# A change to a kernel

A Trainium2 kernel in Tile for eight cores. Each change is traced through the code before it is run; then its result is given, and at the end why.

## The inputs

From the reference program:

~~~python
D_MODEL = 1024
BATCH = 1
SEQ = 256
DEPTH = 2
CHUNK = 64
Q_BLOCK = 128
A_HEADS = 8
A_HEAD_DIM = 64
IDX_HEADS = 4
IDX_DIM = 64
TOPK_MAX = 256
B_HEADS = 4
B_HEAD_DIM = 64
C_HEADS = 8
C_HEAD_DIM = 64
REL_BUCKETS = 32
REL_MAX_DIST = 128
D_FF = 2816
N_EXPERTS = 8
TOP_K_EXPERTS = 2
D_FF_EXPERT = 3584
EPS = 1e-6
SUBLN_EPS = 1e-5
A_WIDTH = A_HEADS * A_HEAD_DIM
B_WIDTH = B_HEADS * 2 * B_HEAD_DIM
C_WIDTH = C_HEADS * C_HEAD_DIM
BRANCH_WIDTHS = (A_WIDTH, B_WIDTH, C_WIDTH)
MIX_WIDTH = A_WIDTH + B_WIDTH + C_WIDTH
N_BRANCHES = 3
IN_SIZES = (A_WIDTH, A_WIDTH, A_WIDTH,
            IDX_HEADS * IDX_DIM, IDX_DIM, IDX_HEADS,
            B_WIDTH, B_WIDTH, B_WIDTH,
            C_WIDTH, C_WIDTH, C_WIDTH,
            N_BRANCHES * D_MODEL)
IN_WIDTH = sum(IN_SIZES)
N_DENSE = (DEPTH + 1) // 2
N_MOE = DEPTH // 2
kernel_name = "hybrid_dsa_diff_stickbreak_moe_block"
_drawn_inputs = setup_float32
def setup_float32(seed: int = 0) -> dict:
    key = jax.random.key(0)
    ks = jax.random.split(key, 24)
    nrm = jax.random.normal
    f32 = jnp.float32
    w_br = jnp.concatenate(
        [nrm(ks[7 + j], (DEPTH, w, D_MODEL), f32) * w ** -0.5 for j, w in enumerate(BRANCH_WIDTHS)],
        axis=1)
    return {
        "x": nrm(ks[0], (BATCH, SEQ, D_MODEL), f32),
        "c": nrm(ks[1], (BATCH, D_MODEL), f32),
        "w_ada": nrm(ks[2], (DEPTH, D_MODEL, 6 * D_MODEL), f32) * 0.5 * D_MODEL ** -0.5,
        "b_ada": nrm(ks[3], (DEPTH, 6 * D_MODEL), f32) * 0.02,
        "norm1_g": 1.0 + 0.02 * nrm(ks[4], (DEPTH, D_MODEL), f32),
        "norm2_g": 1.0 + 0.02 * nrm(ks[5], (DEPTH, D_MODEL), f32),
        "w_in": nrm(ks[6], (DEPTH, D_MODEL, IN_WIDTH), f32) * D_MODEL ** -0.5,
        "w_br": w_br,
        "w_out": nrm(ks[10], (DEPTH, D_MODEL, D_MODEL), f32) * D_MODEL ** -0.5,
        "rel_bias": nrm(ks[11], (REL_BUCKETS, A_HEADS + B_HEADS), f32) * 0.5,
        "lam_params": nrm(ks[12], (DEPTH, 4, B_HEAD_DIM), f32) * 0.1,
        "subln_g": 1.0 + 0.02 * nrm(ks[13], (DEPTH, 2 * B_HEAD_DIM), f32),
        "ffn_w1": nrm(ks[14], (N_DENSE, D_MODEL, D_FF), f32) * D_MODEL ** -0.5,
        "ffn_w3": nrm(ks[15], (N_DENSE, D_MODEL, D_FF), f32) * D_MODEL ** -0.5,
        "ffn_w2": nrm(ks[16], (N_DENSE, D_FF, D_MODEL), f32) * D_FF ** -0.5,
        "router_w": nrm(ks[17], (N_MOE, D_MODEL, N_EXPERTS), f32) * D_MODEL ** -0.5,
        "router_b": nrm(ks[18], (N_MOE, N_EXPERTS), f32) * 0.01,
        "moe_w1": nrm(ks[19], (N_MOE, N_EXPERTS, D_MODEL, D_FF_EXPERT), f32) * D_MODEL ** -0.5,
        "moe_w3": nrm(ks[20], (N_MOE, N_EXPERTS, D_MODEL, D_FF_EXPERT), f32) * D_MODEL ** -0.5,
        "moe_w2": nrm(ks[21], (N_MOE, N_EXPERTS, D_FF_EXPERT, D_MODEL), f32) * D_FF_EXPERT ** -0.5,
        "final_g": 1.0 + 0.02 * nrm(ks[22], (D_MODEL,), f32),
    }
def setup_float32(seed=0):
    import zlib
    import numpy as np
    out = dict(_drawn_inputs(seed))
    spreads = {}
    factors = {'norm1_g': 4.492,
     'norm2_g': 2.927,
     'lam_params': 3.734,
     'subln_g': 7.828,
     'router_b': 23.502,
     'final_g': 7.994}
    for name, (base, spread) in spreads.items():
        noise = np.random.default_rng([zlib.crc32(name.encode()), seed]).standard_normal(out[name].shape)
        drawn = base * np.exp(spread * noise) if base else spread * noise
        out[name] = __import__('jax').numpy.asarray(drawn.astype(out[name].dtype))
    for name, factor in factors.items():
        out[name] = (out[name] * factor).astype(out[name].dtype)
    return out
def setup_inputs():
    return {k: jnp.asarray(v).astype(jnp.bfloat16) for k, v in setup_float32(0).items()}
~~~

## The kernel

This version passes the check below. Parts that the changes do not touch are left out, as marked.

~~~python
import math
import numpy as np
import ml_dtypes
import concourse.bass as bass
from concourse import mybir
from concourse.kernels.custom_comms.mesh import (
    tile_mesh_allgather_device,
    tile_mesh_alltoall_device,
)
DBG = None
ALL = [list(range(8))]
AX = ("core_a", "core_b", "hbm")
BF = mybir.dt.bfloat16
F16 = mybir.dt.float16
F32 = mybir.dt.float32
ACT = mybir.ActivationFunctionType
OP = mybir.AluOpType
X = mybir.AxisListType.X
NEG = -1.0e30
TAKEN = -3.0e38
AHEAD = 3
BUCKETS = [(15, -256, -91), (14, -90, -64), (13, -63, -46), (12, -45, -32), (11, -31, -23), (10, -22, -16),
# ... lines 23 to 26 left out
QI, KI, WI, KA = (0, 0), (0, 256), (0, 320), (0, 324)
QCB, KCB, V0 = (2, 0), (2, 128), (2, 256)
def input_shard_spec():
    return {
        "ffn_w1": (None, None, AX),
        "ffn_w3": (None, None, AX),
        "ffn_w2": (None, AX, None),
        "moe_w1": (None, AX, None, None),
        "moe_w3": (None, AX, None, None),
        "moe_w2": (None, AX, None, None),
        "x": (None, AX, None),
        "w_ada": (None, None, AX),
        "b_ada": (None, AX),
    }
def _consts():
    bf = ml_dtypes.bfloat16
    c = {}
    onehot = np.zeros((32, 512), np.float32)
    for b, lo, hi in BUCKETS:
        onehot[b, lo + 256:hi + 257] = 1
    i = np.arange(128)
    ident = np.eye(128, dtype=np.float32)
    anti = ident[::-1].copy()
    anti32 = np.zeros((128, 128), np.float32)
    for b in range(4):
        anti32[32 * b:32 * b + 32, 32 * b:32 * b + 32] = np.eye(32)[::-1]
    key = np.arange(256)
    cm0 = np.where(i[:, None] < key[None, :], 0.0, NEG)
    cm1 = np.where(i[:, None] < i[None, :], 0.0, NEG)
    c["pack"] = np.concatenate([ident, anti, anti32, cm0, cm1], 1).astype(bf)
    bm = np.zeros((128, 2, 256), np.float32)
    for h in range(2):
        q = h * 128 + (127 - i)
        bm[:, h] = np.where(key[None, :] // 64 <= q[:, None] // 64, 0.0, NEG)
    c["onehot"] = onehot.astype(bf)
    tri = np.where(i[:, None] >= i[None, :], -1.0, 0.0)
    rep = (i[:, None] % 32 == i[None, :] % 32).astype(np.float32)
    h1 = (i[:, None] // 32 == np.arange(4)[None, :]).astype(np.float32)
    f32 = np.concatenate([ident, tri, -np.ones((128, 128)), rep, h1], 1).astype(np.float32)
    c["blob"] = np.concatenate([c.pop("pack").view(np.uint16), bm.reshape(128, 512).astype(bf).view(np.uint16),
                                np.ascontiguousarray(f32).view(np.uint16)], 1).view(bf)
    lim = np.zeros((8, 258), np.float32)
    for r in range(8):
        lim[r, :256] = np.where(key < 64 * (r // 2 + 1), 0.0, NEG)
        lim[r, 256 + r % 2] = 1.0
    c["lim"] = lim.astype(np.float32)
    return c
def kernel(tc, ins, outs):
    nc = tc.nc
    out = outs[0]
    V, S, T, G = nc.vector, nc.scalar, nc.tensor, nc.gpsimd
    cst = {k: nc.inline_tensor(v, name="cst_" + k) for k, v in _consts().items()}
    pid = nc.sync.partition_id()
    head = pid // 2
    spid = nc.scalar.partition_id()
    shalf = spid % 2
    def dump(name, ap, core_shape=None):
        if DBG is None:
            return
        t = nc.dram_tensor("dbg_" + name, list(ap.shape), ap.dtype)
        nc.scalar.dma_start(out=t[:], in_=ap)
        DBG[name] = "dbg_" + name
    import contextlib
    with contextlib.ExitStack() as es:
        one = es.enter_context(tc.sbuf_pool(name="one", bufs=1))
        mw = es.enter_context(tc.sbuf_pool(name="mw", bufs=14))
        wk = es.enter_context(tc.sbuf_pool(name="wk", bufs=1))
        ps = es.enter_context(tc.psum_pool(name="ps", bufs=3))
        pt = es.enter_context(tc.psum_pool(name="pt", bufs=5))
        dr = es.enter_context(tc.tile_pool(name="dr", bufs=1, space=bass.MemoryType.DRAM))
        def psum(name):
            return ps.tile([128, 512], F32, tag="ps", name=name)
        def psa(name):
            return pt.tile([128, 512], F32, tag="pt", name=name)
        blob = one.tile([128, 2312], BF, name="blob")
        pack, bmask, cf = blob[:, 0:768], blob[:, 768:1280], blob[:, 1280:2312].bitcast(F32)
        vec = one.tile([54, 128], BF, name="vec")
        crow = one.tile([8, 128], BF, name="crow")
        xrow = one.tile([32, 1024], BF, name="xrow")
        lim = one.tile([128, 258], F32, name="lim")
        onehot = one.tile([32, 512], BF, name="onehot")
        relb = one.tile([32, 12], BF, name="relb")
        nc.scalar.dma_start(out=crow[:], in_=ins["c"][0].rearrange("(k m) -> k m", m=128))
        nc.sync.dma_start(out=blob[:, 0:128], in_=cst["blob"][:, 0:128])
        warm = one.tile([128, 1], F32, name="warm")
# ... lines 112 to 119 left out
        nc.scalar.dma_start(out=blob[:, 128:2312], in_=cst["blob"][:, 128:2312])
        nc.scalar.dma_start(out=relb[:], in_=ins["rel_bias"][:, :])
        nc.scalar.dma_start(out=onehot[:], in_=cst["onehot"][:, :])
        nc.scalar.dma_start(out=lim[:], in_=cst["lim"][bass.ds(spid, 1), :].to_broadcast([128, 258]))
        def logexp():
            tc.keep_in_program_order(S.preload_act_table_set("natural_log_exp_and_others"))
        ada, win, wx = [None, None], [None, None], [None, None]
        def slot(name, a, b):
            return mw.tile([128, a, b], BF, tag="mw", name=name)
        bulk = []
        SYNC = mybir.DependencyInfo(mybir.DependencyClass.Sync, mybir.DependencyReason.DATA)
        def load(dst, src):
            d = nc.sync.dma_start(out=dst, in_=src)
            if len(bulk) >= AHEAD:
                tc.add_manual_dep(d.ins, bulk[-AHEAD].ins.name, SYNC, reason="bulk loads leave the rings to the exchanges")
            bulk.append(d)
        def load_k(dst, src, parts=1):
            n = 8 // parts
            for q in range(parts):
                load(dst[:, q * n:q * n + n, :], src[:, q * n:q * n + n, :])
        def load_ada(l):
            src = ins["w_ada"][l].rearrange("(k p) n -> p k n", p=128)
            ada[l] = (slot(f"ada{l}_0", 8, 512), slot(f"ada{l}_1", 8, 256))
            load_k(ada[l][0], src[:, :, 0:512], 4)
            load_k(ada[l][1], src[:, :, 512:768], 2)
        def load_in(l):
            src = ins["w_in"][l].rearrange("(k p) n -> p k n", p=128)
            w = win[l] = [slot(f"win{l}_{i}", 8, 512) for i in range(3)] + [slot(f"win{l}_3", 8, 384)]
            for ti, dst, off, n, idx in ((0, 0, 1536, 324, None), (0, 324, 512, 128, head), (1, 0, 0, 512, None),
                                         (2, 256, 1024, 64, pid), (2, 320, 4420, 64, pid), (2, 384, 2884, 128, head),
                                         (2, 0, 3396, 64, pid), (2, 64, 1860, 64, pid), (2, 128, 3908, 64, pid), (2, 192, 2372, 64, pid),
                                         (3, 0, 4932, 384, pid)):
                s = src[:, :, off:off + n] if idx is None else src[:, :, bass.ds(idx * n + off, n)]
                load_k(w[ti][:, :, dst:dst + n], s, 4 if n > 128 else n // 64)
        def load_br(l):
            t = [slot(f"wb{l}_{j}", 4, 1024) for j in range(3)]
            o = [slot(f"wo{l}_{j}", 4, 1024) for j in range(2)]
            wx[l] = (t, o)
            for dst, src in zip((t[2], t[1], t[0], o[0], o[1]), (ins["w_br"][l, 1024:], ins["w_br"][l, 512:1024], ins["w_br"][l, 0:512],
                                                                 ins["w_out"][l, 0:512], ins["w_out"][l, 512:])):
                for q in range(4):
                    load(dst[:, q, :], src[128 * q:128 * q + 128, :])
# ... lines 162 to 173 left out
        wr = one.tile([128, 8, 8], BF, name="wr")
        nc.sync.dma_start(out=wr[:], in_=ins["router_w"][0].rearrange("(k p) e -> p k e", p=128))
        br = one.tile([32, 8], BF, name="br")
        nc.sync.dma_start(out=br[:], in_=ins["router_b"][:, :].to_broadcast([32, 8]))
        lamp = one.tile([128, 2, 256], BF, name="lamp")
# ... lines 179 to 181 left out
        moe_src = {n: ins[n][0, 0] for n in ("moe_w1", "moe_w3", "moe_w2")}
        def load_moe(n, i):
            if n == "moe_w2":
                t = slot(f"{n}_{i}", 4, 1024)
                for q in range(4):
                    load(t[:, q, :], moe_src[n][(4 * i + q) * 128:(4 * i + q + 1) * 128, :])
                return t
            t = slot(f"{n}_{i}", 8, 512)
            src = moe_src[n][:, i * 512:(i + 1) * 512].rearrange("(k p) n -> p k n", p=128)
            for q in range(4):
                load(t[:, 2 * q:2 * q + 2, :], src[:, 2 * q:2 * q + 2, :])
            return t
        moe1 = [(load_moe("moe_w1", i), load_moe("moe_w3", i)) for i in range(7)]
        moe2 = [load_moe("moe_w2", i) for i in range(7)]
        ident, anti, anti32 = pack[:, 0:128], pack[:, 128:256], pack[:, 256:384]
        cm0, cm1 = pack[:, 384:640], pack[:, 640:768]
        identf, tri, mones = cf[:, 0:128], cf[:, 128:256], cf[:, 256:384]
        rep, h1hot = cf[:, 384:512], cf[:, 512:516]
        eps6 = one.tile([128, 1], F32, name="eps6")
        G.memset(eps6[:], 1e-6)
        eps5 = one.tile([128, 1], F32, name="eps5")
        G.memset(eps5[:], 1e-5)
        cps = ps.tile([128, 8], BF, tag="ps", name="cpsum")
        T.transpose(cps[:], crow[:], ident[0:8, 0:8])
        sc_c = one.tile([128, 8, 2], BF, name="sc_c")
        csil = one.tile([128, 8], F32, name="csil")
# ... lines 208 to 211 left out
        vps = ps.tile([128, 54], BF, tag="ps", name="vps")
        T.transpose(vps[:], vec[:], ident[0:54, 0:54])
        vt = one.tile([128, 54], F32, name="vt")
        V.tensor_copy(vt[:], vps[:])
        n1g = [vt[:, 12:20], vt[:, 20:28]]
        n2g = [vt[:, 28:36], vt[:, 36:44]]
        fg = vt[:, 44:52]
        sub = [vt[:, 52:53], vt[:, 53:54]]
        def ada_mm(l):
            p = psum("ada")
            mine = one.tile([128, 6], F32, name=f"mine{l}")
# ... lines 223 to 232 left out
        modt = [one.tile([128, 8, 6], F32, name=f"mod{l}") for l in range(2)]
        mod = {}
        xt = one.tile([128, 8, 32], F32, name="xt")
        xps = ps.tile([128, 8, 32], BF, tag="ps", name="xps")
# ... lines 237 to 241 left out
        fsb = one.tile([12, 512], BF, name="fsb")
        V.tensor_copy(fsb[:], fps[0:12, :])
        fdr = dr.tile([12, 512], BF, name="fdr")
        nc.scalar.dma_start(out=fdr[:], in_=fsb[:])
        biasA = one.tile([128, 2, 256], BF, name="biasA")
        biasB = one.tile([128, 2, 256], BF, name="biasB")
        def skew(dst, row, start, n):
            src = fdr[bass.ds(row, 1), bass.ds(start, 256)]
            nc.scalar.dma_start(out=dst, in_=bass.AP(src.tensor, src.offset, [[1, n], [1, 256]]))
        for hh in range(8):
# ... lines 252 to 256 left out
        for l in range(2):
            pr = wk.tile([128, 2, 64], F32, name="lpr")
            V.tensor_tensor(pr[:], lamp[:, l, :].rearrange("p (a b d) -> p a b d", a=2, b=2)[:, :, 0, :],
                            lamp[:, l, :].rearrange("p (a b d) -> p a b d", a=2, b=2)[:, :, 1, :], OP.mult)
            sm = wk.tile([128, 2], F32, name="lsm")
            V.tensor_reduce(sm[:], pr[:], axis=X, op=OP.add)
            S.activation(sm[:], sm[:], ACT.Exp)
            t = one.tile([128, 1], F32, name=f"nlam{l}")
# ... lines 265 to 268 left out
        qbd = one.tile([128, 4, 128], F32, name="qbd")
        G.memset(qbd[:], 0.0)
        def bc(ap8):
            return ap8.unsqueeze(2).to_broadcast([128, 8, 32])
        def rms():
            sq = wk.tile([128, 8, 32], F32, tag="y0", name="sq")
            V.tensor_tensor(sq[:], xt[:], xt[:], OP.mult)
            sqs = wk.tile([128, 32], F32, name="sqs")
            V.tensor_reduce(sqs[:], sq[:].rearrange("p k t -> p t k"), axis=X, op=OP.add)
            sp = psum("sp")
            T.matmul(sp[:, 0:32], lhsT=mones, rhs=sqs[:], start=True, stop=True)
            r = wk.tile([128, 32], F32, name="rstd")
            S.activation(r[:], sp[:, 0:32], ACT.Ln, scale=-1.0 / 1024, bias=eps6[:])
            S.activation(r[:], r[:], ACT.Exp, scale=-0.5)
            return r[:].unsqueeze(1).to_broadcast([128, 8, 32])
        @contextlib.contextmanager
        def exchange(*tiles):
            with tc.collective(replica_groups=ALL, shared_outs=[t[:] for t in tiles], sems=len(tiles)) as cc:
                sems = iter(cc.sems)
                def send(tile_, src, pattern=None, dst=None):
                    sem = next(sems)
                    kw = {"repeat": pattern} if pattern else {"rearrange": "R P S F -> S P R F"}
                    inc = cc.remote_dma_broadcast_einops(tile_[:] if dst is None else dst, src, remote_sem=sem, **kw)
                    cc.wait_inc(sem, inc, acquire=[tile_[:]])
                yield send
        def pair(parts, x):
            V.tensor_copy(parts[0], x)
            if len(parts) == 2:
                V.tensor_tensor(parts[1], x, parts[0], OP.subtract)
        def norm_mod(gain, scl, shf, name, npr=2):
            a = wk.tile([128, 8], F32, name="again")
            V.scalar_tensor_tensor(a[:], scl, 1.0, gain, OP.add, OP.mult)
            r = rms()
            h = wk.tile([128, 8, 32], F32, name="hown")
            V.tensor_tensor(h[:], xt[:], bc(a[:]), OP.mult)
            V.tensor_tensor(h[:], h[:], r, OP.mult)
            hb = [wk.tile([128, 8, 32], F16, name=f"hb{i}") for i in range(npr)]
            hg = [wk.tile([128, 8, 256], F16, name=f"hg{i}") for i in range(npr)]
            with exchange(*hg) as send:
                for i in range(npr):
                    if i == 0:
                        V.tensor_tensor(hb[0][:], h[:], bc(shf), OP.add)
                        V.tensor_tensor(h[:], h[:], bc(shf), OP.add)
                    else:
                        V.tensor_tensor(hb[1][:], h[:], hb[0][:], OP.subtract)
                    send(hg[i], hb[i][:], "R p k t -> S p k R t", hg[i][:].rearrange("p k (r t) -> p k r t", r=8))
            return h, hb, hg
        def reduce_add(pw, gate):
            rv = wk.tile([128, 8, 256], BF, tag="x1", name="rv")
            tile_mesh_alltoall_device(tc, rv[:], pw[:].rearrange("p s k t -> p s (k t)"), replica_groups=ALL)
            rp = psum("rp")
            for r in range(8):
                T.matmul(rp[:, 0:256], lhsT=ident, rhs=rv[:, r, :], start=r == 0, stop=r == 7)
            d = wk.tile([128, 8, 32], F32, tag="y1", name="dx")
            V.tensor_tensor(d[:], rp[:, 0:256].rearrange("p (k t) -> p k t", t=32), bc(gate), OP.mult)
            V.tensor_tensor(xt[:], xt[:], d[:], OP.add)
        def acc(out_, lhs, rhs, seq):
            for i, x in enumerate(seq):
                T.matmul(out_, lhsT=lhs(*x), rhs=rhs(*x), start=i == 0, stop=i == len(seq) - 1)
        def mixer(l):
            w = win[l]
            h, hb, hg = norm_mod(n1g[l], mod[6 * l + 1], mod[6 * l], f"n1{l}")
            dump(f"h{l}", h[:])
            KP = [(pr, k) for pr in range(2) for k in range(8)]
            NO = 2 if l == 0 else 1
            def proj(p, c, n, seq=KP):
                acc(p, lambda pr, k: w[c[0]][:, k, c[1]:c[1] + n], lambda pr, k: hg[pr][:, k, :], seq)
            p = psum("qi")
            for i in range(4):
                acc(p[0:64, i * 32:(i + 1) * 32], lambda pr, k: w[0][:, k, 64 * i:64 * i + 64], lambda pr, k: hb[pr][:, k, :], KP)
            acc(p[0:32, 128:132], lambda pr, k: hb[pr][:, k, :], lambda pr, k: w[0][:, k, 320:324], KP)
            qi = wk.tile([64, 128], F32, name="qi")
            V.tensor_copy(qi[:], p[0:64, 0:128])
            wit = wk.tile([32, 4], F32, name="wit")
            V.tensor_copy(wit[:], p[0:32, 128:132])
            T.matmul(p[:, 132:136], lhsT=rep[0:32, :], rhs=wit[:], start=True, stop=True)
            wi4 = wk.tile([128, 4], F32, name="wi4")
            wi = wk.tile([128, 1], F32, name="wi")
# ... lines 347 to 355 left out
            kag = wk.tile([128, 8, 128], F32, tag="x0", name="kag")
            vag = wk.tile([128, 2, 8, 64], F32, tag="x1", name="vag")
            crv = wk.tile([128, 8, 32], F32, name="crv")
            brv = wk.tile([128, 8, 32], F32, name="brv")
            grv = wk.tile([128, 8, 3, 32], F32, tag="x3", name="grv")
            gates = grv[:].rearrange("p r f t -> p (r f) t")
            with exchange(kag, vag, grv, crv, brv, *([modt[1]] if l == 0 else [])) as send:
                pk = psum("ki")
                proj(pk[0:64, 0:256], KI, 64)
                ki = wk.tile([64, 256], F32, name="ki")
# ... lines 366 to 368 left out
                kas = wk.tile([128, 128], F32, name="kas")
# ... lines 370 to 373 left out
                rw = wk.tile([128, 256], F32, tag="y0", name="rw")
                V.tensor_scalar(rw[:], pd[:, 0:256], 0.0, wi[:], OP.max, OP.mult)
                pv = psum("v")
                def proj_v(a):
                    acc(pv[:, a * 256:(a + 1) * 256], lambda pr, k: hg[pr][:, k, a * 128:(a + 1) * 128], lambda pr, k: w[2][:, k, 256:512], KP)
                proj_v(0)
                p = psum("score")
                T.matmul(p[:, 0:256], lhsT=rep, rhs=rw[:], start=True, stop=True)
                sc = wk.tile([128, 256], F32, tag="y1", name="sc")
                V.tensor_tensor(sc[:], p[:, 0:256], lim[:, 0:256], OP.add)
                m8 = wk.tile([128, 8], F32, name="m8")
# ... lines 385 to 387 left out
                mk = wk.tile([128, 256], BF, name="mk")
# ... lines 389 to 391 left out
                vas = wk.tile([128, 2, 64], F32, name="vas")
                S.copy(vas[:], pv3[:, :, 0:64])
                send(vag, vas[:], "R p b d -> S p b R d")
                kcb = wk.tile([128, 256], F32, name="kcb")
                qcb = wk.tile([128, 256], F32, name="qcb")
# ... lines 397 to 402 left out
                vc = wk.tile([128, 2, 2, 64], F32, name="vc")
                vb = wk.tile([128, 2, 128], F32, name="vb")
# ... lines 405 to 409 left out
                sp = wk.tile([128, 384], F32, tag="x7", name="sp")
                spl = wk.tile([128, 384], F32, tag="x8", name="spl")
# ... lines 412 to 419 left out
                BLK = ((1, 0, 256), (0, 256, 128))
# ... lines 421 to 423 left out
                nmB = wk.tile([128, 2], F32, name="nmB")
                smB = wk.tile([128, 2], F32, name="smB")
                eB = wk.tile([128, 384], F32, name="eB")
                for i, (a, c, n) in enumerate(BLK):
                    V.tensor_reduce(nmB[:, i:i + 1], sb[:, c:c + n], axis=X, op=OP.max, negate=True)
                GP = KP[0:8 * NO]
                gt = wk.tile([128, 8, 3, 32], F32, tag="x2", name="gt")
# ... lines 431 to 446 left out
                nm = wk.tile([128, 2], F32, name="nmA")
# ... lines 448 to 452 left out
                wc = wk.tile([128, 384], F32, name="wc")
                for i, (a, c, n) in enumerate(BLK):
                    S.activation(eB[:, c:c + n], sb[:, c:c + n], ACT.Exp, bias=nmB[:, i:i + 1], accum_out=smB[:, i:i + 1])
                e = wk.tile([128, 2, 256], F32, tag="x5", name="eA")
                sm = wk.tile([128, 2], F32, name="smA")
# ... lines 458 to 476 left out
                pTb = wk.tile([128, 384], F32, name="pTb")
                V.tensor_copy(pTb[:], tpB[:, 0:384])
                tpA = psa("tpA")
                pTa = wk.tile([128, 2, 2, 128], F32, name="pTa")
# ... lines 481 to 488 left out
                cs = wk.tile([128, 8, 32], F32, tag="y2", name="cs")
# ... lines 490 to 495 left out
                bs = wk.tile([128, 8, 32], F32, name="bs")
# ... lines 497 to 508 left out
                oah = [wk.tile([128, 4, 32], F16, name=f"oa{i}") for i in range(NO)]
# ... lines 510 to 513 left out
            och = [wk.tile([128, 4, 32], F16, name=f"oc{i}") for i in range(NO)]
# ... lines 515 to 517 left out
            obr = wk.tile([128, 4, 32], F32, name="obr")
            V.tensor_tensor(obr[:], brv[:, 0::2, :], brv[:, 1::2, :], OP.add)
            osq = wk.tile([128, 4, 32], F32, name="osq")
# ... lines 521 to 527 left out
            obh = [wk.tile([128, 4, 32], F16, name=f"ob{i}") for i in range(NO)]
            pair([o[:] for o in obh], obr[:])
            if DBG is not None:
                for nm_, t_ in (("oa", oah), ("ob", obh), ("oc", och)):
                    f = wk.tile([128, 4, 32], F32, name="dbgo")
                    V.tensor_tensor(f[:], t_[0][:], t_[NO - 1][:], OP.add)
                    dump(f"{nm_}{l}", f[:])
            mm = wk.tile([128, 3, 8, 32], F32, tag="x6", name="mm")
            CP = [(pr, c) for pr in range(NO) for c in range(4)]
# ... lines 537 to 543 left out
            mp = wk.tile([128, 8, NO, 32], F16, name="mp")
# ... lines 545 to 553 left out
            d = wk.tile([128, 8, 32], F32, tag="y1", name="dx")
# ... lines 555 to 558 left out
            d = wk.tile([128, 8, 32], F32, tag="y2", name="dx")
            V.tensor_tensor(d[:], p4[:, :, 0, :], bc(mod[6 * l + 2]), OP.mult)
            V.tensor_tensor(xt[:], xt[:], d[:], OP.add)
            dump(f"xa{l}", xt[:])
        mine = ada_mm(0)
        with exchange(modt[0]) as send:
            send(modt[0], mine[:], "R p f -> S p R f")
        mixer(0)
        h, hb, hg = norm_mod(n2g[0], mod[4], mod[3], "n20")
        dump("h20", h[:])
        af = [wk.tile([128, 3, 256], F16, tag=f"x{7 + i}", name=f"af{i}") for i in range(2)]
        for b, n in enumerate((128, 128, 96)):
            p1, p3 = psum("f1"), psum("f3")
            for p, w in ((p1, fw1), (p3, fw3)):
                for pr in range(2):
                    for k in range(8):
                        T.matmul(p[0:n, 0:256], lhsT=w[:, k, b * 128:b * 128 + n], rhs=hg[pr][:, k, :], start=pr + k == 0, stop=pr * k == 7)
            s1 = wk.tile([128, 256], F32, tag="y2", name="s1")
# ... lines 577 to 580 left out
        rf = [wk.tile([128, 8, 128], F32, tag=f"x{q + 2}", name=f"rf{q}") for q in range(2)]
        with exchange(*rf) as send:
            for q in range(2):
                pf = wk.tile([128, 8, 4, 32], F32, tag=f"x{q}", name=f"pf{q}")
# ... lines 585 to 593 left out
                d = wk.tile([128, 4, 32], F32, name=f"df{q}")
                V.tensor_reduce(d[:].rearrange("p k t -> p (k t)"), rv[:].rearrange("p r f -> p f r"), axis=X, op=OP.add)
                V.tensor_tensor(d[:], d[:], mod[5][:, 4 * q:4 * q + 4].unsqueeze(2).to_broadcast([128, 4, 32]), OP.mult)
                V.tensor_tensor(xt[:, 4 * q:4 * q + 4, :], xt[:, 4 * q:4 * q + 4, :], d[:], OP.add)
        dump("xm0", xt[:])
        mixer(1)
        h, hb, hg = norm_mod(n2g[1], mod[10], mod[9], "n21", 1)
        dump("h21", h[:])
        wrf = one.tile([128, 8, 8], F32, name="wrf")
        V.tensor_copy(wrf[:], wr[:])
        p = psum("rl")
        for k in range(8):
            T.matmul(p[0:32, 0:8], lhsT=h[:, k, :], rhs=wrf[:, k, :], start=k == 0, stop=k == 7)
        rl = wk.tile([32, 8], F32, name="rl")
        V.tensor_tensor(rl[:], p[0:32, 0:8], br[:], OP.add)
        dump("rl", rl[:])
        m8 = wk.tile([32, 8], F32, name="rm8")
        V.max(m8[:], rl[:])
        nm1 = wk.tile([32, 1], F32, name="nm1")
        V.tensor_scalar(nm1[:], m8[:, 0:1], -1.0, None, OP.mult)
        e2 = wk.tile([32, 1], F32, name="e2")
        S.activation(e2[:], m8[:, 1:2], ACT.Exp, bias=nm1[:])
        V.tensor_scalar(e2[:], e2[:], 1.0, None, OP.add)
        V.reciprocal(e2[:], e2[:])
        ex = wk.tile([32, 8], F32, name="ex")
        S.activation(ex[:], rl[:], ACT.Exp, bias=nm1[:])
        ge = wk.tile([32, 8], F32, name="ge")
        V.tensor_scalar(ge[:], rl[:], m8[:, 1:2], e2[:], OP.is_ge, OP.mult)
        cb = wk.tile([32, 8, 2], F32, name="cb")
        V.tensor_tensor(cb[:, :, 0], ge[:], ex[:], OP.mult)
        V.tensor_copy(cb[:, :, 1], cb[:, :, 0])
        cr = wk.tile([32, 8, 2], F32, name="cr")
        tile_mesh_alltoall_device(tc, cr[:], cb[:], replica_groups=ALL)
        cps = psum("cps")
        for r in range(8):
            T.matmul(cps[:, r * 32:(r + 1) * 32], lhsT=cr[:, r, 0:1].to_broadcast([32, 128]), rhs=identf[0:32, 0:32], start=True, stop=True)
        comb = wk.tile([128, 8, 32], F32, name="comb")
        V.tensor_copy(comb[:].rearrange("p r t -> p (r t)"), cps[:, 0:256])
        dump("comb", comb[:])
        am = one.tile([128, 32, 256], BF, tag="am", name="am")
        tc.keep_in_program_order(S.preload_act_table(ACT.Silu))
        for i in range(7):
            t1, t3 = moe1[i]
            for b in range(4):
                p1, p3 = psum("m1"), psum("m3")
                for p, w in ((p1, t1), (p3, t3)):
                    for k in range(8):
                        T.matmul(p[:, 0:256], lhsT=w[:, k, b * 128:(b + 1) * 128], rhs=hg[0][:, k, :], start=k == 0, stop=k == 7)
                s1 = wk.tile([128, 256], F32, tag="y2", name="s1")
                S.activation(s1[:], p1[:, 0:256], ACT.Silu)
                V.tensor_tensor(am[:, 4 * i + b, :], p3[:, 0:256], s1[:], OP.mult)
        logexp()
        yp = [psa(f"y{k}") for k in range(4)]
        for i in range(7):
            t2 = moe2[i]
            for b in range(4):
                f = 4 * i + b
                for k in range(8):
                    T.matmul(yp[k // 2][:, (k % 2) * 256:(k % 2) * 256 + 256], lhsT=t2[:, b, k * 128:(k + 1) * 128], rhs=am[:, f, :],
                             start=f == 0 and k % 2 == 0, stop=f == 27, skip_group_check=True)
        pw = wk.tile([128, 8, 8, 32], BF, tag="x0", name="pw")
        for k in range(8):
            V.tensor_tensor(pw[:, :, k, :], yp[k // 2][:, (k % 2) * 256:(k % 2) * 256 + 256].rearrange("p (s t) -> p s t", t=32), comb[:], OP.mult)
        reduce_add(pw, mod[11])
        dump("xm1", xt[:])
        r = rms()
        y = wk.tile([128, 8, 32], F32, name="hown")
        V.tensor_tensor(y[:], xt[:], bc(fg), OP.mult)
        yb = wk.tile([128, 8, 32], BF, name="hb")
        V.tensor_tensor(yb[:], y[:], r, OP.mult)
        yps = [ps.tile([32, 512], BF, tag="ps", name=f"yps{i}") for i in range(2)]
        for k in range(8):
            T.transpose(yps[k // 4][:, (k % 4) * 128:(k % 4 + 1) * 128], yb[:, k, :], ident)
        yr = wk.tile([32, 1024], BF, tag="x5", name="yr")
        V.tensor_copy(yr[:, 0:512], yps[0][:])
        S.copy(yr[:, 512:1024], yps[1][:])
        yg = one.tile([32, 8, 1024], BF, tag="am", name="yg")
        tile_mesh_allgather_device(tc, yg[:], yr[:], "R p f -> S p R f", replica_groups=ALL)
        nc.scalar.dma_start(out=out[0].rearrange("(r p) d -> p r d", p=32), in_=yg[:])
~~~

## The check

Each version is built for the chip and then run in the instruction-level simulator with its race detector on. The run must end, and the outputs must be finite and agree with the reference within bounds. A version can fail by a data race, a semaphore race, a deadlock, NaN or inf, wrong values, a read of memory that it has not written, or a refusal by the build. The simulator fills memory that was never written with NaN and refuses most reads of bytes that still belong to an earlier tile. Tile gives a tile its slot at its first write; tiles of one tag take their slots in the order in which the code first writes them, while other ready work may be reordered; a deadlock over slots is found when the kernel is built.

## Change 1, to the kernel above

~~~diff
--- before.py
+++ after.py
@@ -19,6 +19,7 @@
 NEG = -1.0e30
 TAKEN = -3.0e38
 AHEAD = 3
+CAP = 96
 BUCKETS = [(15, -256, -91), (14, -90, -64), (13, -63, -46), (12, -45, -32), (11, -31, -23), (10, -22, -16),
            (9, -15, -12), (8, -11, -8), (7, -7, -7), (6, -6, -6), (5, -5, -5), (4, -4, -4), (3, -3, -3),
            (2, -2, -2), (1, -1, -1), (0, 0, 0), (17, 1, 1), (18, 2, 2), (19, 3, 3), (20, 4, 4), (21, 5, 5),
@@ -62,7 +63,7 @@
     tri = np.where(i[:, None] >= i[None, :], -1.0, 0.0)
     rep = (i[:, None] % 32 == i[None, :] % 32).astype(np.float32)
     h1 = (i[:, None] // 32 == np.arange(4)[None, :]).astype(np.float32)
-    f32 = np.concatenate([ident, tri, -np.ones((128, 128)), rep, h1], 1).astype(np.float32)
+    f32 = np.concatenate([ident, tri, -np.ones((128, 128)), rep, h1, np.tile(key + 1.0, (128, 1))], 1).astype(np.float32)
     c["blob"] = np.concatenate([c.pop("pack").view(np.uint16), bm.reshape(128, 512).astype(bf).view(np.uint16),
                                 np.ascontiguousarray(f32).view(np.uint16)], 1).view(bf)
     lim = np.zeros((8, 258), np.float32)
@@ -78,6 +79,7 @@
     cst = {k: nc.inline_tensor(v, name="cst_" + k) for k, v in _consts().items()}
     pid = nc.sync.partition_id()
     head = pid // 2
+    vpid = nc.vector.partition_id()
     spid = nc.scalar.partition_id()
     shalf = spid % 2
     def dump(name, ap, core_shape=None):
@@ -98,8 +100,8 @@
             return ps.tile([128, 512], F32, tag="ps", name=name)
         def psa(name):
             return pt.tile([128, 512], F32, tag="pt", name=name)
-        blob = one.tile([128, 2312], BF, name="blob")
-        pack, bmask, cf = blob[:, 0:768], blob[:, 768:1280], blob[:, 1280:2312].bitcast(F32)
+        blob = one.tile([128, 2824], BF, name="blob")
+        pack, bmask, cf = blob[:, 0:768], blob[:, 768:1280], blob[:, 1280:2824].bitcast(F32)
         vec = one.tile([54, 128], BF, name="vec")
         crow = one.tile([8, 128], BF, name="crow")
         xrow = one.tile([32, 1024], BF, name="xrow")
@@ -117,7 +119,7 @@
         G.dma_start(out=vec[44:52], in_=ins["final_g"].rearrange("(k m) -> k m", m=128))
         G.dma_start(out=vec[52:54], in_=ins["subln_g"][:, :])
         nc.scalar.dma_start(out=xrow[:], in_=ins["x"][0])
-        nc.scalar.dma_start(out=blob[:, 128:2312], in_=cst["blob"][:, 128:2312])
+        nc.scalar.dma_start(out=blob[:, 128:2824], in_=cst["blob"][:, 128:2824])
         nc.scalar.dma_start(out=relb[:], in_=ins["rel_bias"][:, :])
         nc.scalar.dma_start(out=onehot[:], in_=cst["onehot"][:, :])
         nc.scalar.dma_start(out=lim[:], in_=cst["lim"][bass.ds(spid, 1), :].to_broadcast([128, 258]))
@@ -196,7 +198,7 @@
         ident, anti, anti32 = pack[:, 0:128], pack[:, 128:256], pack[:, 256:384]
         cm0, cm1 = pack[:, 384:640], pack[:, 640:768]
         identf, tri, mones = cf[:, 0:128], cf[:, 128:256], cf[:, 256:384]
-        rep, h1hot = cf[:, 384:512], cf[:, 512:516]
+        rep, h1hot, iota1 = cf[:, 384:512], cf[:, 512:516], cf[:, 516:772]
         eps6 = one.tile([128, 1], F32, name="eps6")
         G.memset(eps6[:], 1e-6)
         eps5 = one.tile([128, 1], F32, name="eps5")
@@ -295,39 +297,31 @@
             V.tensor_copy(parts[0], x)
             if len(parts) == 2:
                 V.tensor_tensor(parts[1], x, parts[0], OP.subtract)
-        def norm_mod(gain, scl, shf, name, npr=2):
+        def norm_mod(gain, scl, shf, npr=2):
             a = wk.tile([128, 8], F32, name="again")
             V.scalar_tensor_tensor(a[:], scl, 1.0, gain, OP.add, OP.mult)
             r = rms()
             h = wk.tile([128, 8, 32], F32, name="hown")
             V.tensor_tensor(h[:], xt[:], bc(a[:]), OP.mult)
             V.tensor_tensor(h[:], h[:], r, OP.mult)
-            hb = [wk.tile([128, 8, 32], F16, name=f"hb{i}") for i in range(npr)]
+            hb = [wk.tile([128, 8, 32], F16, name=f"hb{i}") for i in range(max(npr, 1))]
+            V.tensor_tensor(hb[0][:], h[:], bc(shf), OP.add)
+            V.tensor_tensor(h[:], h[:], bc(shf), OP.add)
+            if npr == 0:
+                return h, hb, None
             hg = [wk.tile([128, 8, 256], F16, name=f"hg{i}") for i in range(npr)]
             with exchange(*hg) as send:
                 for i in range(npr):
-                    if i == 0:
-                        V.tensor_tensor(hb[0][:], h[:], bc(shf), OP.add)
-                        V.tensor_tensor(h[:], h[:], bc(shf), OP.add)
-                    else:
+                    if i == 1:
                         V.tensor_tensor(hb[1][:], h[:], hb[0][:], OP.subtract)
                     send(hg[i], hb[i][:], "R p k t -> S p k R t", hg[i][:].rearrange("p k (r t) -> p k r t", r=8))
             return h, hb, hg
-        def reduce_add(pw, gate):
-            rv = wk.tile([128, 8, 256], BF, tag="x1", name="rv")
-            tile_mesh_alltoall_device(tc, rv[:], pw[:].rearrange("p s k t -> p s (k t)"), replica_groups=ALL)
-            rp = psum("rp")
-            for r in range(8):
-                T.matmul(rp[:, 0:256], lhsT=ident, rhs=rv[:, r, :], start=r == 0, stop=r == 7)
-            d = wk.tile([128, 8, 32], F32, tag="y1", name="dx")
-            V.tensor_tensor(d[:], rp[:, 0:256].rearrange("p (k t) -> p k t", t=32), bc(gate), OP.mult)
-            V.tensor_tensor(xt[:], xt[:], d[:], OP.add)
         def acc(out_, lhs, rhs, seq):
             for i, x in enumerate(seq):
                 T.matmul(out_, lhsT=lhs(*x), rhs=rhs(*x), start=i == 0, stop=i == len(seq) - 1)
         def mixer(l):
             w = win[l]
-            h, hb, hg = norm_mod(n1g[l], mod[6 * l + 1], mod[6 * l], f"n1{l}")
+            h, hb, hg = norm_mod(n1g[l], mod[6 * l + 1], mod[6 * l])
             dump(f"h{l}", h[:])
             KP = [(pr, k) for pr in range(2) for k in range(8)]
             NO = 2 if l == 0 else 1
@@ -564,7 +558,7 @@
         with exchange(modt[0]) as send:
             send(modt[0], mine[:], "R p f -> S p R f")
         mixer(0)
-        h, hb, hg = norm_mod(n2g[0], mod[4], mod[3], "n20")
+        h, hb, hg = norm_mod(n2g[0], mod[4], mod[3])
         dump("h20", h[:])
         af = [wk.tile([128, 3, 256], F16, tag=f"x{7 + i}", name=f"af{i}") for i in range(2)]
         for b, n in enumerate((128, 128, 96)):
@@ -597,76 +591,185 @@
                 V.tensor_tensor(xt[:, 4 * q:4 * q + 4, :], xt[:, 4 * q:4 * q + 4, :], d[:], OP.add)
         dump("xm0", xt[:])
         mixer(1)
-        h, hb, hg = norm_mod(n2g[1], mod[10], mod[9], "n21", 1)
-        dump("h21", h[:])
         wrf = one.tile([128, 8, 8], F32, name="wrf")
         V.tensor_copy(wrf[:], wr[:])
-        p = psum("rl")
-        for k in range(8):
-            T.matmul(p[0:32, 0:8], lhsT=h[:, k, :], rhs=wrf[:, k, :], start=k == 0, stop=k == 7)
-        rl = wk.tile([32, 8], F32, name="rl")
-        V.tensor_tensor(rl[:], p[0:32, 0:8], br[:], OP.add)
-        dump("rl", rl[:])
-        m8 = wk.tile([32, 8], F32, name="rm8")
-        V.max(m8[:], rl[:])
-        nm1 = wk.tile([32, 1], F32, name="nm1")
-        V.tensor_scalar(nm1[:], m8[:, 0:1], -1.0, None, OP.mult)
-        e2 = wk.tile([32, 1], F32, name="e2")
-        S.activation(e2[:], m8[:, 1:2], ACT.Exp, bias=nm1[:])
-        V.tensor_scalar(e2[:], e2[:], 1.0, None, OP.add)
-        V.reciprocal(e2[:], e2[:])
-        ex = wk.tile([32, 8], F32, name="ex")
-        S.activation(ex[:], rl[:], ACT.Exp, bias=nm1[:])
-        ge = wk.tile([32, 8], F32, name="ge")
-        V.tensor_scalar(ge[:], rl[:], m8[:, 1:2], e2[:], OP.is_ge, OP.mult)
-        cb = wk.tile([32, 8, 2], F32, name="cb")
-        V.tensor_tensor(cb[:, :, 0], ge[:], ex[:], OP.mult)
-        V.tensor_copy(cb[:, :, 1], cb[:, :, 0])
-        cr = wk.tile([32, 8, 2], F32, name="cr")
-        tile_mesh_alltoall_device(tc, cr[:], cb[:], replica_groups=ALL)
-        cps = psum("cps")
-        for r in range(8):
-            T.matmul(cps[:, r * 32:(r + 1) * 32], lhsT=cr[:, r, 0:1].to_broadcast([32, 128]), rhs=identf[0:32, 0:32], start=True, stop=True)
-        comb = wk.tile([128, 8, 32], F32, name="comb")
-        V.tensor_copy(comb[:].rearrange("p r t -> p (r t)"), cps[:, 0:256])
-        dump("comb", comb[:])
-        am = one.tile([128, 32, 256], BF, tag="am", name="am")
+        identh = one.tile([128, 128], F16, name="identh")
+        V.tensor_copy(identh[:], ident)
+        h, hb, _ = norm_mod(n2g[1], mod[10], mod[9], 0)
+        dump("h21", h[:])
+        hm = [wk.tile([128, 4, 2, 128], F16, tag=f"hg{i}", name=f"hm{i}") for i in range(2)]
+        wall = wk.tile([128, 2, 8], F32, name="wall")
+        with exchange(*hm, wall) as send:
+            for i in range(2):
+                send(hm[i], hb[0][:, 4 * i:4 * i + 4, :].rearrange("p k (a q) -> p k a q", a=2), "R p k a q -> S p k a R q",
+                     hm[i][:].rearrange("p k a (r q) -> p k a r q", r=8))
+            p = psum("rl")
+            for a in range(2):
+                for k in range(8):
+                    T.matmul(p[0:16, 8 * a:8 * a + 8], lhsT=h[:, k, 16 * a:16 * a + 16], rhs=wrf[:, k, :], start=k == 0, stop=k == 7)
+            rl = wk.tile([16, 2, 8], F32, name="rl")
+            def b8(ap):
+                return ap.to_broadcast([16, 2, 8])
+            V.tensor_tensor(rl[:], p[0:16, 0:16].rearrange("p (a e) -> p a e", a=2), br[0:16].unsqueeze(1).to_broadcast([16, 2, 8]), OP.add)
+            dump("rl", rl[:])
+            m8 = wk.tile([16, 2, 8], F32, name="rm8")
+            for a in range(2):
+                V.max(m8[:, a, :], rl[:, a, :])
+            ex = wk.tile([16, 2, 8], F32, name="ex")
+            V.tensor_tensor(ex[:], rl[:], b8(m8[:, :, 0:1]), OP.subtract)
+            S.activation(ex[:], ex[:], ACT.Exp)
+            ge = wk.tile([16, 2, 8], F32, name="ge")
+            V.tensor_tensor(ge[:], rl[:], b8(m8[:, :, 1:2]), OP.is_ge)
+            V.tensor_tensor(ge[:], ge[:], ex[:], OP.mult)
+            gs = wk.tile([16, 2, 1], F32, name="gs")
+            V.tensor_reduce(gs[:, :, 0], ge[:], axis=X, op=OP.add)
+            V.reciprocal(gs[:], gs[:])
+            cb = wk.tile([16, 2, 8], F32, name="cb")
+            V.tensor_tensor(cb[:], ge[:], b8(gs[:]), OP.mult)
+            send(wall, cb[:].rearrange("p a e -> p (a e)"), "R p f -> S (R p) f", wall[:].rearrange("p a e -> p (a e)"))
         tc.keep_in_program_order(S.preload_act_table(ACT.Silu))
+        w2t = wk.tile([128, 2], F32, name="w2t")
+        V.tensor_copy(w2t[:].unsqueeze(2), wall[:, :, bass.ds(vpid, 1)])
+        seln = wk.tile([128, 2], F32, name="seln")
+        V.tensor_scalar(seln[:], w2t[:], 0.0, -1.0, OP.is_gt, OP.mult)
+        sel = wk.tile([128, 2], F32, name="sel")
+        V.tensor_scalar(sel[:], w2t[:], 0.0, None, OP.is_gt)
+        p = psum("pos")
+        T.matmul(p[:, 0:2], lhsT=tri, rhs=sel[:], start=True, stop=False)
+        T.matmul(p[:, 1:2], lhsT=mones, rhs=seln[:, 0:1], start=False, stop=False)
+        T.matmul(p[:, 0:2], lhsT=mones, rhs=seln[:], start=False, stop=True)
+        slot1 = wk.tile([128, 2], F32, name="slot1")
+        V.scalar_tensor_tensor(slot1[:], p[:, 0:2], 1.0, sel[:], OP.add, OP.mult)
+        G1 = wk.tile([128, 2, CAP], F16, name="G1")
+        for a in range(2):
+            V.tensor_scalar(G1[:, a, :], iota1[:, 0:CAP], slot1[:, a:a + 1], None, OP.is_equal)
+        ht = wk.tile([128, 2, 1024], F16, tag="x1", name="ht")
+        for a in range(2):
+            p = ps.tile([128, 1024], F16, tag="ps", name="htp")
+            for k in range(8):
+                T.transpose(p[:, k * 128:(k + 1) * 128], hm[k // 4][:, k % 4, a, :], identh[:])
+            (S.copy if a else V.tensor_copy)(ht[:, a, :], p[:, :])
+        hx = wk.tile([128, 8, CAP], F16, tag="wc", name="hx")
+        for i in range(2):
+            p = psum("hx")
+            for kk in range(4):
+                for a in range(2):
+                    T.matmul(p[:, kk * CAP:(kk + 1) * CAP], lhsT=ht[:, a, (4 * i + kk) * 128:(4 * i + kk + 1) * 128], rhs=G1[:, a, :], start=a == 0, stop=a == 1)
+            (S.copy if i else V.tensor_copy)(hx[:, 4 * i:4 * i + 4, :].rearrange("p k c -> p (k c)"), p[:, 0:4 * CAP])
+        GwT = wk.tile([CAP, 256], F16, name="GwT")
+        Gw = wk.tile([128, 2, CAP], F16, name="Gw")
+        p = ps.tile([128, 256], F16, tag="ps", name="gwp")
+        for a in range(2):
+            V.tensor_scalar(Gw[:, a, :], iota1[:, 0:CAP], slot1[:, a:a + 1], w2t[:, a:a + 1], OP.is_equal, OP.mult)
+            T.transpose(p[0:CAP, a * 128:a * 128 + 128], Gw[:, a, :], identh[:])
+        V.tensor_copy(GwT[:], p[0:CAP, :])
+        V.tensor_scalar(wall[:], wall[:], 0.0, None, OP.is_gt)
+        p = psum("cnt")
+        T.matmul(p[:, 0:16], lhsT=mones, rhs=wall[:].rearrange("p a e -> p (a e)"), start=True, stop=True)
+        cn = wk.tile([128, 8], F32, name="cn")
+        V.tensor_reduce(cn[:], p[:, 0:16].rearrange("p (a e) -> p e a", a=2), axis=X, op=OP.add)
+        most = wk.tile([128, 1], F32, name="most")
+        V.tensor_reduce(most[:], cn[:], axis=X, op=OP.min, negate=True)
+        mosti = wk.tile([128, 1], mybir.dt.int32, name="mosti")
+        V.tensor_copy(mosti[:], most[:])
+        am = one.tile([128, 28, CAP], BF, tag="am", name="am")
         for i in range(7):
-            t1, t3 = moe1[i]
-            for b in range(4):
-                p1, p3 = psum("m1"), psum("m3")
-                for p, w in ((p1, t1), (p3, t3)):
+            p1, p3 = psum("m1"), psa("m3")
+            for p, w in ((p1, moe1[i][0]), (p3, moe1[i][1])):
+                for b in range(4):
                     for k in range(8):
-                        T.matmul(p[:, 0:256], lhsT=w[:, k, b * 128:(b + 1) * 128], rhs=hg[0][:, k, :], start=k == 0, stop=k == 7)
-                s1 = wk.tile([128, 256], F32, tag="y2", name="s1")
-                S.activation(s1[:], p1[:, 0:256], ACT.Silu)
-                V.tensor_tensor(am[:, 4 * i + b, :], p3[:, 0:256], s1[:], OP.mult)
+                        T.matmul(p[:, b * CAP:(b + 1) * CAP], lhsT=w[:, k, b * 128:(b + 1) * 128], rhs=hx[:, k, :], start=k == 0, stop=k == 7)
+            s1 = wk.tile([128, 4 * CAP], F32, tag="x7", name="s1m")
+            S.activation(s1[:], p1[:, 0:4 * CAP], ACT.Silu)
+            V.tensor_tensor(am[:, 4 * i:4 * i + 4, :].rearrange("p b c -> p (b c)"), p3[:, 0:4 * CAP], s1[:], OP.mult)
         logexp()
-        yp = [psa(f"y{k}") for k in range(4)]
-        for i in range(7):
-            t2 = moe2[i]
-            for b in range(4):
-                f = 4 * i + b
-                for k in range(8):
-                    T.matmul(yp[k // 2][:, (k % 2) * 256:(k % 2) * 256 + 256], lhsT=t2[:, b, k * 128:(k + 1) * 128], rhs=am[:, f, :],
-                             start=f == 0 and k % 2 == 0, stop=f == 27, skip_group_check=True)
-        pw = wk.tile([128, 8, 8, 32], BF, tag="x0", name="pw")
-        for k in range(8):
-            V.tensor_tensor(pw[:, :, k, :], yp[k // 2][:, (k % 2) * 256:(k % 2) * 256 + 256].rearrange("p (s t) -> p s t", t=32), comb[:], OP.mult)
-        reduce_add(pw, mod[11])
+        def scatter(y, wts, halfw, n0, n1, pw):
+            for n in range(n0, n1):
+                p = psa("sct")
+                for q, (yy, ww) in enumerate(zip(y, wts)):
+                    T.matmul(p[:, 0:256], lhsT=yy[:, (n - n0) * 128:(n - n0) * 128 + 128], rhs=ww, start=q == 0, stop=q == len(y) - 1)
+                dst = pw[:, :, n - n0, :].rearrange("p r (a q) -> p r a q", a=2)
+                (S.copy if n % 2 else V.tensor_copy)(dst, p[:, 0:256].rearrange("p (a r q) -> p r a q", a=2, r=8))
+        def add_in(rv, n0, n1):
+            p = psum("rp")
+            c = 32 * (n1 - n0)
+            for r in range(8):
+                T.matmul(p[:, 0:c], lhsT=ident, rhs=rv[:, r, :], start=r == 0, stop=r == 7)
+            d = wk.tile([128, n1 - n0, 32], F32, tag="y1", name="dx")
+            V.tensor_tensor(d[:], p[:, 0:c].rearrange("p (k t) -> p k t", t=32), mod[11][:, n0:n1].unsqueeze(2).to_broadcast([128, n1 - n0, 32]), OP.mult)
+            V.tensor_tensor(xt[:, n0:n1], xt[:, n0:n1], d[:], OP.add)
+        rvm = [wk.tile([128, 8, 128], BF, tag=f"x{i + 2}", name=f"rvm{i}") for i in range(2)]
+        with exchange(*rvm) as send:
+            for hh in range(2):
+                yp = psa("y")
+                for f in range(28):
+                    T.matmul(yp[0:CAP, :], lhsT=am[:, f, :], rhs=moe2[f // 4][:, f % 4, 512 * hh:512 * hh + 512], start=f == 0, stop=f == 27)
+                yb = wk.tile([CAP, 512], BF, tag=("kcb", "qcb")[hh], name=f"yb{hh}")
+                S.copy(yb[:], yp[0:CAP, :])
+                pw = wk.tile([128, 8, 4, 32], BF, tag=("x5", "pTa")[hh], name=f"pwm{hh}")
+                scatter([yb], [GwT[:]], None, 4 * hh, 4 * hh + 4, pw)
+                send(rvm[hh], pw[:].rearrange("p s k t -> p s (k t)"))
+                add_in(rvm[hh], 4 * hh, 4 * hh + 4)
+        REST = 256 - CAP
+        RH = REST // 2
+        over = nc.values_load(mosti[0:1, 0:1], min_val=0, max_val=256)
+        with tc.If(over > CAP):
+            G2 = wk.tile([128, 2, REST], F16, tag="G1", name="G2")
+            p = ps.tile([128, 512], F16, tag="ps", name="gwp2")
+            GwT2 = wk.tile([RH, 2, 256], F16, tag="x5", name="GwT2")
+            for a in range(2):
+                V.tensor_scalar(G2[:, a, :], iota1[:, CAP:256], slot1[:, a:a + 1], w2t[:, a:a + 1], OP.is_equal, OP.mult)
+                for q in range(2):
+                    T.transpose(p[0:RH, q * 256 + a * 128:q * 256 + a * 128 + 128], G2[:, a, q * RH:(q + 1) * RH], identh[:])
+            V.tensor_copy(GwT2[:].rearrange("p q t -> p (q t)"), p[0:RH, :])
+            for a in range(2):
+                V.tensor_scalar(G2[:, a, :], iota1[:, CAP:256], slot1[:, a:a + 1], None, OP.is_equal)
+            hx2 = wk.tile([128, 8, REST], F16, tag="x2", name="hx2")
+            for k in range(8):
+                p = psum("hx2")
+                for a in range(2):
+                    T.matmul(p[:, 0:REST], lhsT=ht[:, a, k * 128:(k + 1) * 128], rhs=G2[:, a, :], start=a == 0, stop=a == 1)
+                V.tensor_copy(hx2[:, k, :], p[:, 0:REST])
+            y2p = [psa(f"y2_{i}") for i in range(4)]
+            for f in range(28):
+                wa = slot(f"wa{f}", 3, 1024)
+                for i, nm in enumerate(("moe_w1", "moe_w3")):
+                    nc.sync.dma_start(out=wa[:, i, :].rearrange("p (k n) -> p k n", k=8), in_=moe_src[nm][:, f * 128:(f + 1) * 128].rearrange("(k p) n -> p k n", p=128))
+                nc.sync.dma_start(out=wa[:, 2, :], in_=moe_src["moe_w2"][f * 128:(f + 1) * 128, :])
+                p1, p3 = psum("m1b"), psum("m3b")
+                for i, p in enumerate((p1, p3)):
+                    for k in range(8):
+                        T.matmul(p[:, 0:REST], lhsT=wa[:, i, k * 128:(k + 1) * 128], rhs=hx2[:, k, :], start=k == 0, stop=k == 7)
+                s1 = wk.tile([128, REST], F32, tag="x7", name="s1b")
+                S.activation(s1[:], p1[:, 0:REST], ACT.Silu)
+                am2 = wk.tile([128, REST], BF, tag="x8", name="am2")
+                V.tensor_tensor(am2[:], p3[:, 0:REST], s1[:], OP.mult)
+                for q in range(2):
+                    for hh in range(2):
+                        T.matmul(y2p[2 * q + hh][0:RH, :], lhsT=am2[:, q * RH:(q + 1) * RH], rhs=wa[:, 2, 512 * hh:512 * hh + 512], start=f == 0, stop=f == 27)
+            y2 = wk.tile([RH, 2, 1024], BF, tag="x0", name="y2")
+            for q in range(2):
+                for hh in range(2):
+                    V.tensor_copy(y2[:, q, 512 * hh:512 * hh + 512], y2p[2 * q + hh][0:RH, :])
+            pw2 = wk.tile([128, 8, 8, 32], BF, tag="x3", name="pw2")
+            scatter([y2[:, q, :] for q in range(2)], [GwT2[:, q, :] for q in range(2)], None, 0, 8, pw2)
+            rv2 = wk.tile([128, 8, 256], BF, tag="hg0", name="rv2")
+            tile_mesh_alltoall_device(tc, rv2[:], pw2[:].rearrange("p s k t -> p s (k t)"), replica_groups=ALL)
+            add_in(rv2, 0, 8)
+            logexp()
         dump("xm1", xt[:])
         r = rms()
         y = wk.tile([128, 8, 32], F32, name="hown")
         V.tensor_tensor(y[:], xt[:], bc(fg), OP.mult)
         yb = wk.tile([128, 8, 32], BF, name="hb")
         V.tensor_tensor(yb[:], y[:], r, OP.mult)
-        yps = [ps.tile([32, 512], BF, tag="ps", name=f"yps{i}") for i in range(2)]
-        for k in range(8):
-            T.transpose(yps[k // 4][:, (k % 4) * 128:(k % 4 + 1) * 128], yb[:, k, :], ident)
-        yr = wk.tile([32, 1024], BF, tag="x5", name="yr")
-        V.tensor_copy(yr[:, 0:512], yps[0][:])
-        S.copy(yr[:, 512:1024], yps[1][:])
-        yg = one.tile([32, 8, 1024], BF, tag="am", name="yg")
-        tile_mesh_allgather_device(tc, yg[:], yr[:], "R p f -> S p R f", replica_groups=ALL)
-        nc.scalar.dma_start(out=out[0].rearrange("(r p) d -> p r d", p=32), in_=yg[:])
+        yg = [slot(f"yg{i}", 8, 512) for i in range(2)]
+        with exchange(*yg) as send:
+            for i in range(2):
+                p = ps.tile([32, 512], BF, tag="ps", name=f"yps{i}")
+                for k in range(4):
+                    T.transpose(p[:, k * 128:(k + 1) * 128], yb[:, 4 * i + k, :], ident)
+                yr = wk.tile([32, 512], BF, tag=f"x{5 + i}", name=f"yr{i}")
+                (S.copy if i else V.tensor_copy)(yr[:], p[:])
+                send(yg[i], yr[:], "R p f -> S p R f", yg[i][0:32])
+                (nc.scalar if i else nc.sync).dma_start(out=out[0].rearrange("(r p) d -> p r d", p=32)[:, :, 512 * i:512 * i + 512], in_=yg[i][0:32])
~~~

### Trace

**1. Hunks in order.**
- `CAP = 96`. `iota1` is appended to the constants; `blob` goes from 2312 to 2824 columns.
- `vpid`, a Vector partition id.
- `norm_mod` loses `name`, gains `npr == 0`. `reduce_add` goes.
- Router: 16-row halves, an exchange of `hm0`, `hm1` (tags `hg0`, `hg1`) and `wall`.
- Dispatch: `slot1`, `G1`, `ht` (x1), `hx` (wc), `Gw`, `GwT`, the count `mosti`.
- Experts on 96 columns: `am` [128,28,96], banks `m1` (ps) and `m3` (pt).
- Combine: `rvm` (x2, x3), `pwm` (x5, pTa), `yb` (kcb, qcb), `scatter`, `add_in`.
- `tc.If(over > CAP)`: tokens past 96, weights streamed through `mw`, one all-to-all.
- Output: `yg0`, `yg1` in `mw` slots, split by column half.

**2. Constants.** The f32 block has 128·4 + 4 + 256 = 772 columns, which is 1544 bf16 columns; 768 + 512 + 1544 = 2824. The two loads cover 0:128 and 128:2824. `iota1 = cf[:, 516:772]` holds 1..256. Every byte is written and the old offsets do not move.

**3. `norm_mod`.** Calls now pass three arguments, or four with 0. With `npr=2`, `hb[0]` is written before the exchange opens, `hb[1]` inside it, each before its `send`. With 0, `hb` still has one tile and returns before `hg`. No printed caller passes the old `name`.

**4. Do token orders agree?** A rank's token t is 16a + q. `hm` is written as "S p k a R q", so within half a column 16r + q is rank r's token. `wall` is written "S (R p) f" from `cb` [16,16], so partition 16r + q, columns 8a + e. Both index the same token. The runs in `hm` are 32 bytes, legal for a DMA, only slow. Partition starts of 16r concern a DMA, not a compute engine. All 128 partitions of `wall` are covered by the eight senders, and `send` passes `acquire=[tile_[:]]` for each tile.

**5. Router arithmetic.** The two groups in `rl` write [0:16, 0:8] and [0:16, 8:16]. The second `start` clears the bank's bits, but the first group has ended at k=7; the Trainium skill's PSUM page says that bits, not data, are cleared. `ex` is exp(l − m1), `ge` keeps the top two, and `gs` is their sum's reciprocal. The weights equal the old formula's. `V.max` gets eight values.

**6. Rank positions.** `tri[i,j]` is −1 for i ≥ j, so the first matmul gives −Σ_{k≥m} sel. The third adds the total through mones·seln, leaving Σ_{k<m}. The second adds half 0's total to column 1. Suspicion: does the middle matmul on one column break the group? Column 1 has its bit from the `start` matmul, so it adds; the last adds on both. (p+1)·sel gives 1-based slots, 0 for unselected, which matches no `iota1` value. `sel`, `seln` and `w2t` all precede their readers.

**7. Dynamic slice.** `wall[:, :, bass.ds(vpid, 1)]` is read by Vector, the engine that owns `vpid`. Shape [128,2,1] matches `w2t[:].unsqueeze(2)`. The later in-place `V.tensor_scalar(wall[:], ...)` comes after that read and is tracked on the same tile. Expert r on rank r is what the removed all-to-all assumed too.

**8. Gather.** `htp` is [128,1024] F16 = 2048 bytes, one bank; transposes are F16 throughout, unit step, even count. Group kk of `hx` writes kk·96..: 0, 96, 192, 288 to 384, inside 512, each finished before the next `start`. `ht` puts tokens on partitions, so out is [feature, slot]. `hx` is 8·96·2 = 1536 bytes, equal to `wc`'s 384·4.

**9. `Gw`.** `p` holds both halves before `V.tensor_copy(GwT[:], p[0:CAP, :])`; [96,256] each side. `Gw` has its own tile, so `G1` is not overwritten before the `hx` matmuls.

**10. Experts.** For i = 0, 3, 6: four groups of eight matmuls per bank, columns to 384. `am[:, 4i:4i+4]` fills 0:28, and f = 0..27 reads just those. `yp[0:96, :]` is one bank with one group. `yb` is 1024 bytes, the size of `kcb`.

**11. Combine.** `scatter` with n0 = 0 then 4 reads `yb` columns 0..511. PSUM columns (a r q) go to `pw` as r, (a q), rank r's token order. `pwm` is 2048 bytes, within `eA` and `pTa`. `rvm` is [128,8,128], which fits the default pattern "R P S F -> S P R F". `add_in` sums eight ranks and uses `mod[11][:, n0:n1]` with a [128,4,32] `d`. `pt` has five slots; `yp` is copied out before four `sct` tiles need more.

**12. Can the branch differ between cores?** `cnt` is −count over all 16 columns of the gathered `wall`, summed over a; `min` with `negate` gives the maximum count over every expert. All ranks hold the same `wall`, so all take the same side, and the all-to-all inside meets its peers. `mosti` is int32 written by Vector from an exact float; the bound 256 holds.

**13. Inside the branch.** REST = 160, RH = 80. `G2` is read by its transposes before it is rewritten for the gather; both are tracked. `gwp2` spans columns to 512. `y2p` takes four of five `pt` slots, `m1b`/`m3b` two of three `ps` slots. At f = 14 `wa14` reuses a slot whose reader is matmul f earlier; no reader waits on a later load. `wa` is 6144 bytes in an 8192-byte slot. `sct` follows the copies to `y2`, so `pt` frees. `ht` (x1) is not reassigned. `hx2` (x2) and `pw2` (x3) follow `add_in` of both `rvm`. `rv2` (hg0) follows the `htp` transposes. The branch ends with `logexp()`, so the Exp/Ln in `rms` has its set either way.

**14. Space.** `am` shrinks from 16384 to 5376 bytes per partition; `blob` grows 1024, the small tiles about 2 KiB. Total falls.

**15. Output.** `yg` tiles are mw slots of 8192 bytes. Only `[0:32]` is written remotely and only `[0:32]` is read. `yr` [32,512] matches; the two output DMAs write disjoint columns.

**16. Forecast.** No printed line yields a fault. The riskiest new access is the collective inside `tc.If`, closed by `most` being computed from the gathered `wall` on every rank. What remains open is how the builder treats a collective and slot releases inside a conditional. The omitted lines, `ada_mm` among them, carry no changed name that could be seen. The expected result is a pass.

Verdict before the run: it passes the check (chance of passing: 80 in 100).

### Result

The version passed the check.

## Why change 1 passed

A near version deadlocked:

~~~text
concourse.bass_interp.DeadlockException: Deadlock detected!
Tile rv2_3933 (needed by I-3935, InstRemoteDMABroadcastHostgenTriggerAnt from custom_comms/mesh.py::135) is waiting for a slot of tag 'x1' of pool 'wk' (bufs=1); all of that tag's slots are held by ht_2327.
If the tiles on a line above must be live at the same time, raise bufs= for their tag or give some of them another tag.
Core 0, ins I-3938, InstRemoteDMABroadcastHostgenTriggerAnt from custom_comms/mesh.py::144 deadlocked waiting for instruction I-3935, InstRemoteDMABroadcastHostgenTriggerAnt from custom_comms/mesh.py::135 to complete in instruction I-3938
[cut]
~~~

From that version to this one:

~~~diff
--- before.py
+++ after.py
@@ -754,5 +754,5 @@
             pw2 = wk.tile([128, 8, 8, 32], BF, tag="x3", name="pw2")
             scatter([y2[:, q, :] for q in range(2)], [GwT2[:, q, :] for q in range(2)], None, 0, 8, pw2)
-            rv2 = wk.tile([128, 8, 256], BF, tag="x1", name="rv2")
+            rv2 = wk.tile([128, 8, 256], BF, tag="hg0", name="rv2")
             tile_mesh_alltoall_device(tc, rv2[:], pw2[:].rearrange("p s k t -> p s (k t)"), replica_groups=ALL)
             add_in(rv2, 0, 8)
~~~

The easiest place to break was the receive tile of the all-to-all inside `tc.If(over > CAP)`. `rv2` is first written there, so it needs a slot there, and `wk` has `bufs=1`.

In the near version its tag was `x1`. The message says `rv2_3933` waits for that tag's only slot, held by `ht_2327`. `ht` is written before the branch, and its last readers are the `hx2` matmuls inside it (`lhsT=ht[:, a, ...]`). Those matmuls come before `rv2` in the code, yet the slot is still held. Likely, the release of a tile made outside the arm comes only after the branch, which is one scheduling unit. The branch cannot end before `rv2` is written, so nothing can move. Holder and waiter come from the message; the release point is inferred.

Now `tag="hg0"` closes it: that slot's last holder, `hm0`, is last read by the `htp` transposes before the branch. Its size fits: 8·256·2 = 4096 bytes, equal to `hg0`. The arm's other reused tags, `G1`, `x5`, `x2`, `x3`, `x7`, `x8`, `x0`, `y1`, the `mw` slots and the PSUM tags `ps` and `pt`, show no outside holder read inside the arm in the printed lines.

The near version failed at build, so it gives no program for a chip.

The trace in hindsight. The forecast was right. Step 13 decided it: it saw that `ht` "(x1) is not reassigned" and that `rv2` "(hg0) follows the `htp` transposes". It did not say why this mattered, namely that a slot whose outside tile is read inside the arm stays held. Step 16 instead named the collective in the branch as riskiest and left "slot releases inside a conditional" open; that was a guess about the builder. The pass settles that this arrangement builds, and the near message shows the one that does not. Recounted: 2824 columns, `hx` 1536 bytes, `pwm` 2048, `wa` 6144, `am` 5376 all hold. No run printed here shows which side of the branch was executed.

To carry over. When a Tile change adds a conditional that first writes tiles on reused `bufs=1` tags, list each tag's previous holder and check that it is last read before the branch; in this case a tile from outside that was read inside kept its slot.
